# A change to a kernel

A Trainium2 kernel in raw Bass. Each change is traced through the code before it is run; then its result is given, and at the end why.

## The inputs

From the reference program:

~~~python
D_MODEL = 1024
BATCH = 1
SEQ = 1024
DEPTH = 1
RET_HEADS = 4
RET_DK = 128
RET_DV = 128
RET_CHUNK = 128
ROPE_BASE = 10000.0
GDN_HEADS = 4
GDN_DK = 128
GDN_DV = 128
GDN_CHUNK = 64
CONV_K = 4
NSA_HEADS = 8
NSA_GROUPS = 2
NSA_HPG = NSA_HEADS // NSA_GROUPS
NSA_DK = 64
CMP_LEN = 32
CMP_STRIDE = 16
CMP_HIDDEN = 128
SLC_BLOCK = 64
N_SEL = 8
SLC_Q_CHUNK = 64
WIN = 256
WIN_BLOCK = 128
PLE_DIM = 256
ALPHA = (2 * DEPTH) ** 0.25
BETA_INIT = (8 * DEPTH) ** -0.25
NEG = -1e30
BIG = 1e30
EPS = 1e-6
RET_QK = RET_HEADS * RET_DK
RET_V = RET_HEADS * RET_DV
GDN_QKV = GDN_HEADS * (2 * GDN_DK + GDN_DV)
GDN_V = GDN_HEADS * GDN_DV
NSA_Q = NSA_HEADS * NSA_DK
NSA_KV = NSA_GROUPS * NSA_DK
IN_SPLITS = (RET_QK, RET_QK, RET_V, RET_V,
             GDN_QKV, GDN_HEADS, GDN_HEADS, GDN_V,
             NSA_Q, NSA_KV, NSA_KV, NSA_KV, NSA_KV, NSA_KV, NSA_KV, 3 * NSA_HEADS, NSA_Q,
             3 * D_MODEL)
D_IN = sum(IN_SPLITS)
~~~

The reference program's inputs, by name, type and shape:

~~~text
x: float32 [1, 1024, 1024]
p: float32 [1, 1, 1024, 256]
w_in: float32 [1, 1024, 8992]
gdn_conv_w: float32 [1, 4, 1536]
gdn_a_log: float32 [1, 4]
gdn_dt_bias: float32 [1, 4]
gdn_norm_w: float32 [1, 128]
nsa_pe_k: float32 [1, 32, 64]
nsa_pe_v: float32 [1, 32, 64]
nsa_cmp_w1k: float32 [1, 2048, 128]
nsa_cmp_w2k: float32 [1, 128, 64]
nsa_cmp_w1v: float32 [1, 2048, 128]
nsa_cmp_w2v: float32 [1, 128, 64]
w_branch_a: float32 [1, 512, 1024]
w_branch_b: float32 [1, 512, 1024]
w_branch_c: float32 [1, 512, 1024]
w_out: float32 [1, 1024, 1024]
ln_g: float32 [1, 1024]
ln_b: float32 [1, 1024]
w_ple: float32 [1, 256, 1024]
w_ple_gate: float32 [1, 1024, 1024]
~~~

## The kernel

This version passes the check below. Parts that the changes do not touch are left out, as marked.

~~~python
from contextlib import ExitStack
import numpy as np
import concourse.bass as bass
from concourse import mybir
F32 = mybir.dt.float32
F32R = mybir.dt.float32r
ACT = mybir.ActivationFunctionType
ALU = mybir.AluOpType
AX_X = mybir.AxisListType.X
P = 128
S = 1024
D = 1024
NT = S // P
KD = D // P
HALF = 512
UC = 256
UNIT = KD * UC
HEADS = 4
W4 = HEADS * P
CONV_K = 4
LEVELS = 7
NSMALL = 32
# ... lines 23 to 40 left out
ATANH = tuple(range(19, 0, -2))
PREP_ABS, PREP_LOG, PREP_SS, PREP_DVE = 3, 28, 30, 37
NH = 8
DH = 64
NC = 64
CMP_LEN, CMP_STRIDE = 32, 16
N_SEL = 8
AHEAD = 3
STEPS = NT * NH
# ... lines 50 to 56 left out
def orders():
    s_at, s_cmp, at, cmp_at, uses, group = {e: e + 1 for e in range(AHEAD)}, {0: 0}, {}, {0: 0}, AHEAD + 1, 2
    for e in range(STEPS):
# ... lines 60 to 67 left out
        if e % NH == 5 and e // NH < NT - 1:
            cmp_at[e // NH + 1] = group
            group += 2
# ... lines 71 to 79 stand in the diff
    def __init__(self, eng, sem):
        self.eng, self.sem, self.before, self.here = eng, sem, 0, 0
    def step(self, ins):
        ins.then_inc(self.sem, 1)
        self.here += 1
    def wait(self, back=0):
        self.eng.wait_ge(self.sem, self.before + (self.here - back))
    def value(self):
        return self.before + self.here
    def enter(self, i, per):
        assert not isinstance(self.before, tuple)
        self.start = self.before + self.here
        self.before, self.here = i * per + self.start, 0
    def leave(self, turns, per):
        assert self.here == per, (self.here, per)
        self.before, self.here = self.start + turns * per, 0
def build(nc, io, out):
    with ExitStack() as ctx:
        def sb(name, shape, dt=F32):
            return ctx.enter_context(nc.sbuf_tensor(name + "_sb", shape, dt))
        def sem(name):
            return ctx.enter_context(nc.semaphore(name))
        def scratch(name, shape):
            return nc.dram_tensor(name, shape, F32, kind="Internal").ap()
# ... lines 104 to 114 left out
        aux = ctx.enter_context(nc.psum_tensor("aux", [P, 4, HALF], F32))
# ... lines 116 to 119 left out
        w_lo = sb("w_lo", [P, 2, UNIT], F32R)
        stage = sb("stage", [P, 4, HALF])
        vsw = sb("vsw", [P, NT, UC])
        small = sb("small", [P, NT, NSMALL])
        conv_w = sb("conv_w", [P, 12, CONV_K])
        ident = sb("ident", [P, P])
        ones = sb("ones", [P, 1])
        with ExitStack() as at_start:
            p_hi, p_lo, ple_hi, ple_lo = (at_start.enter_context(nc.sbuf_tensor(n, [P, 2, S], F32R))
                                          for n in ("p_hi", "p_lo", "ple_hi", "ple_lo"))
        gdn_ss = sb("gdn_ss", [P, NT, 12])
        with ExitStack() as in_conv:
            def sb_conv(name, shape):
                return in_conv.enter_context(nc.sbuf_tensor(name + "_sb", shape, F32))
            conv_in = sb_conv("conv_in", [P, 2, CONV_K - 1 + S])
            conv_y = sb_conv("conv_y", [P, 2, S])
            gdn_stage = sb_conv("gdn_stage", [P, NT, UC])
            gdn_sq = sb_conv("gdn_sq", [P, NT, UC])
        with ExitStack() as in_ret:
# ... lines 139 to 156 left out
            ret_dm = sb_ret("ret_dm", [P, HEADS])
            ret_std = sb_ret("ret_std", [P, HEADS])
            ret_rstd = sb_ret("ret_rstd", [P, HEADS])
            ret_norm = sb_ret("ret_norm", [P, HEADS, P])
            ret_out = sb_ret("ret_out", [P, 2, HEADS, P])
        beta = sb("beta", [P, NT, HEADS])
        gates = sb("gates", [P, NT, 3 * 8])
        with ExitStack() as in_gdn:
            def sb_gdn(name, *shape):
# ... lines 166 to 182 stand in the diff
            kq_t = sb_gdn("kq_t", HEADS, 2, P)
            q_dt = sb_gdn("q_dt", HEADS, P)
            g_up = sb_gdn("g_up", HEADS, P)
            decay_t = sb_gdn("decay_t", HEADS, P)
            a_t = sb_gdn("a_t", HEADS, 2, P)
            b_t = sb_gdn("b_t", 2, HEADS, P)
            inv = sb_gdn("inv", HEADS, P)
            inv_t = sb_gdn("inv_t", HEADS, P)
            bi = sb_gdn("bi", HEADS, P)
            w_t = sb_gdn("w_t", HEADS, P)
            v_new = sb_gdn("v_new", HEADS, P)
            g_state = sb_gdn("g_state", HEADS, P)
            g_o = sb_gdn("g_o", HEADS, P)
            g_sq = sb_gdn("g_sq", HEADS, P)
            g_ss = sb_gdn("g_ss", HEADS)
            g_std = sb_gdn("g_std", HEADS)
# ... lines 199 to 204 stand in the diff
            k_sw = sb_nsa("k_sw", 2, S)
            kc_t = sb_nsa("kc_t", NC)
# ... lines 207 to 245 left out
        with ExitStack() as in_br:
# ... lines 247 to 251 left out
            m_gate = sb_br("m_gate", [P, 2, 3, HALF])
        with ExitStack() as in_fin:
            def sb_fin(name, shape, dt=F32):
                return in_fin.enter_context(nc.sbuf_tensor(name + "_sb", shape, dt))
# ... lines 256 to 263 stand in the diff
            ln_std = sb_fin("ln_std", [P, 2])
            ln_rstd = sb_fin("ln_rstd", [P, 2])
# ... lines 266 to 280 left out
        small_ready = sem("small_ready")
# ... lines 282 to 284 left out
        turned_freed = sem("turned_freed")
# ... lines 286 to 308 left out
        g_const = sem("g_const")
        prep_act = sem("prep_act")
        prep_dve = sem("prep_dve")
        prep_pe = sem("prep_pe")
# ... lines 313 to 376 left out
        br_taken = sem("br_taken")
        mixed_ready = sem("mixed_ready")
        mixed_hi = sem("mixed_hi")
        mixed_split = sem("mixed_split")
        wo_part = sem("wo_part")
# ... lines 382 to 388 stand in the diff
        out_done = sem("out_done")
        out_taken = sem("out_taken")
# ... lines 391 to 403 left out
        def _(sp):
            def load(n, src):
                sp.dma_start(w_raw[:, n % 2], src).then_inc(raw_loaded[n % 2], 16)
            def store_ple(g):
                for b in range(4):
                    sp.wait_ge(ple_out, 4 * g + b + 1)
                    sp.dma_start(ple_dram[2 * g + b // 2, :, (b % 2) * HALF:(b % 2 + 1) * HALF],
                                 stage[:, b]).then_inc(stored[b], 16)
            load(0, io["first"][0])
            load(1, io["first"][1])
            sp.dma_start(conv_w[:], io["conv_w"]).then_inc(const_loaded, 16)
            sp.dma_start(ident[:], io["ident"]).then_inc(const_loaded, 16)
# ... lines 416 to 420 left out
            def load_weights(u, slot, n_split):
                sp.wait_ge(w_split, n_split)
                sp.dma_start(w_raw[:, slot], one(io["weights"][bass.ds(u, 1)])).then_inc(raw_loaded[slot], 16)
            def load_branch(ct, slot, n_split):
                sp.wait_ge(w_split, n_split)
                sp.dma_start(w_raw[:, slot, 0:UNIT_BR], one(io["w_branch"][bass.ds(ct, 1)])).then_inc(raw_loaded[slot], 16)
            def load_out(n):
                sp.wait_ge(w_split, U_OUT + n - 1)
                sp.dma_start(w_raw[:, n % 2], io["weights"][U_BR + n]).then_inc(raw_loaded[n % 2], 16)
            with sp.Fori(0, (U_MERGE - 2) // 2) as i:
# ... lines 431 to 433 left out
                load_weights(U_MERGE + s, s, U_MERGE - 1 + s)
            for n, c in enumerate((cos_sin, ret_decay, q_decay, k_decay)):
# ... lines 436 to 441 stand in the diff
                    t = 4 * i + q
# ... lines 443 to 448 left out
                    if s == 1:
# ... lines 450 to 458 stand in the diff
                    sp.wait_ge(g_scaled, 3 * t + 3)
# ... lines 460 to 471 left out
            for dst, src in ((w1[:], io["w1"]), (w2[:], io["w2"]),
                             (pe_t[:], io["pe_t"]), (k_sw[:], nsa_dram[6:8].rearrange("c p n -> p c n"))):
                sp.dma_start(dst, src).then_inc(cmp_loaded, 16)
            sp.wait_ge(cmp_kv_done, 1)
            for dst, name in ((causal_wide, "causal_wide"), (win_mask, "win_mask"), (cmp_mask, "cmp_mask"),
                              (row_valid, "row_valid"), (rank_keep, "rank_keep"), (rank_add, "rank_add"),
                              (earlier, "earlier")):
                sp.dma_start(dst[:], io[name]).then_inc(n_const, 16)
# ... lines 480 to 492 left out
            sp.dma_start(ln_gb, io["ln_gb"]).then_inc(ln_loaded, 16)
# ... lines 494 to 497 left out
            def load_gates(ct):
                for h in range(2):
                    sp.wait_ge(mixed_ready, 2 * ct + h + 1)
# ... lines 501 to 510 left out
            for h in range(2):
                load_out(2 + h)
                sp.dma_start(resid[:, :, h * HALF:(h + 1) * HALF], io["x_tok"][:, :, h * HALF:(h + 1) * HALF]).then_inc(
# ... lines 514 to 516 left out
            def load_ple(t, s, h):
                sp.wait_ge(f_used, NT * h + t + 1)
# ... lines 519 to 527 stand in the diff
                    out_stored, 16)
            sp.wait_ge(out_stored, 16 * NT)
# ... lines 530 to 533 left out
        def _(pool):
            def split(u, slot, size=UNIT):
                hi, lo = w_hi[:, slot, 0:size], w_lo[:, slot, 0:size]
                raw = w_raw[:, slot, 0:size]
                pool.tensor_tensor(hi, raw, ones[:].broadcast_to([P, size]), ALU.mult).then_inc(pool_hi, 1)
                pool.wait_ge(pool_hi, u + 1)
                pool.tensor_tensor(lo, raw, hi.bitcast(F32), ALU.subtract).then_inc(w_split, 1)
# ... lines 541 to 583 left out
            with pool.Fori(0, NT // 2) as i:
                for s in range(2):
# ... lines 586 to 590 left out
                    for dst, c, scalars in ((q_d, 0, s_q_dec), (kb_dec, 1, s_k_beta_dec), (v_b, 2, beta_flat),
                                            (k_e, 1, s_k_end)):
                        pool.tensor_tensor(dst[:], g_in[:, c], by_head(scalars, t), ALU.mult).then_inc(g_scaled_pool, 1)
                    pool.wait_ge(g_decay_exp, t + 1)
                    pool.tensor_tensor(decay_t[:], decay_t[:], over_heads(tri[:, 0]), ALU.mult).then_inc(g_decay_ready, 1)
# ... lines 596 to 611 left out
            for n in range(NT):
                if n >= 4:
                    for g in range(2):
# ... lines 615 to 617 left out
                        pool.tensor_tensor(
# ... lines 619 to 621 left out
                            ALU.add).then_inc(mask_ready, 1)
            pool.wait_ge(acc_ready, 4 * U_BR)
            pool.wait_ge(raw_loaded[1], 8 * (U_BR + 8))
            split(U_BR + 1, 1, UNIT_BR)
            with pool.Fori(0, (KD - 2) // 2) as i:
                for s in range(2):
                    pool.wait_ge(br_done, 12 * i + 6 * (s + 1))
                    pool.wait_ge(raw_loaded[s], 16 * i + 8 * (U_BR + 8) + 16)
                    split(2 * i + U_BR + 2 + s, s, UNIT_BR)
            for n in range(2):
                pool.wait_ge(br_done, 6 * (KD - 1 + n))
# ... lines 633 to 641 stand in the diff
            mm = nc.tensor.matmul
            def parts(dst, left_hi, left_lo, right_hi, right_lo, first, last):
                mm(dst, left_hi, right_hi, start=first, stop=False, skip_group_check=True)
                mm(dst, left_hi, right_lo, start=False, stop=False, skip_group_check=True)
                return mm(dst, left_lo, right_hi, start=False, stop=last, skip_group_check=True)
# ... lines 647 to 675 left out
            def turn_unit(g, slot_of=None):
                for c in range(2):
                    pe.wait_ge(silu_done, 2 * g + c + 1)
                    for h in range(2):
                        pe.wait_ge(turned_freed, 4 * g + 2 * c + h + 1)
# ... lines 681 to 750 left out
            def ret_tile(t, s, fill):
# ... lines 752 to 771 left out
                for h in range(HEADS):
                    mm(aux[:, 2, h * P:(h + 1) * P], ret_s[:, h], v[:, h], start=True, stop=False)
                    last = mm(aux[:, 2, h * P:(h + 1) * P], q_start_t[:, h], ret_state[:, h], start=False, stop=True)
                last.then_inc(ret_o_done, 1)
                fill(6)
# ... lines 777 to 798 stand in the diff
                pe.wait_ge(v_ready, t + 1)
                pe.wait_ge(g_state_ready, t + 1)
# ... lines 801 to 805 left out
                mm(acc[:, 2], tri[:, 1], g_up[:].rearrange("p h n -> p (h n)"), start=True, stop=True).then_inc(
# ... lines 807 to 1029 left out
        def _(act):
# ... lines 1031 to 1056 left out
            act.activation(small[:].rearrange("p t n -> p (t n)"), aux[:, 0, 0:NT * NSMALL], ACT.Copy).then_inc(small_ready, 1)
# ... lines 1058 to 1085 left out
            act.sem_inc(conv_done, 2)
            act.sem_inc(gdn_stored, 16)
            conv_unit(0)
            silu_unit(0)
            with act.Fori(0, 5) as g:
# ... lines 1091 to 1093 left out
            def ple_unit(s):
                for b in range(4):
                    cols = pleg_dram[2 * b:2 * b + 2, :, UC * s:UC * (s + 1)]
# ... lines 1097 to 1103 stand in the diff
                act.activation(stage[:, b], acc[:, b % 2], ACT.Copy).then_inc(acc_freed, 1)
                act.wait_ge(acc_freed, bank0 + b + 5)
                act.dma_start(merge_dram[bass.ds(2 * u + b // 2, 1), :, (b % 2) * HALF:(b % 2 + 1) * HALF]
                              .rearrange("o p n -> (o p) n"), stage[:, b]).then_inc(stored[b], 16)
            act.sem_inc(qk_t_ready, 2)
            with act.Fori(0, NT // 4) as i:
                for q in range(4):
                    s = q % 2
                    t = 4 * i + q
                    for n, dst in enumerate((q_t, k_t)):
# ... lines 1114 to 1116 left out
                        act.activation(dst[:].rearrange("p h n -> p (h n)"), acc[:, 2 + n],
# ... lines 1118 to 1120 left out
                    act.activation(ret_std[:], ret_mv[:, :, 1], ACT.Sqrt).then_inc(ret_std_ready, 1)
                    merge_bank(2 * i + q // 2, 2 * s + 1, 8 * i + 4 * (U_MERGE + q // 2), 32 * i + 16 * (22 + q // 2))
                    act.wait_ge(ret_out_ready, t + 3)
                    act.dma_start(oa_dram[:, :, bass.ds(P * t, P)].rearrange("h p n -> p h n"),
# ... lines 1125 to 1142 stand in the diff
                for s in range(2):
                    t = 2 * i + s
# ... lines 1145 to 1154 left out
                    act.activation(flat(decay_t[:]), acc[:, 2], ACT.Exp).then_inc(g_decay_exp, 1)
                    act.wait_ge(g_ss_ready, t + 1)
                    act.activation(g_std[:], g_ss[:], ACT.Sqrt).then_inc(g_std_ready, 1)
# ... lines 1158 to 1165 left out
                    act.activation(flat(w_t[:]), acc[:, 2], ACT.Copy, scale=-1.0).then_inc(w_ready, 1)
# ... lines 1167 to 1176 left out
            act.activation(g_std[:], g_ss[:], ACT.Sqrt).then_inc(g_std_ready, 1)
            act.wait_ge(g_out_ready, NT + 2)
            act.dma_start(ob_dram[:, :, S:].rearrange("h p n -> p h n"), g_out[:, 0]).then_inc(g_stored[0], 16)
            def ple_bank(u, b):
                act.wait_ge(acc_ready, 4 * u + b + 1)
                act.wait_ge(stored[b], 16 * (20 + u - U_PLE0))
                act.activation(stage[:, b], acc[:, b % 2], ACT.Copy).then_inc(acc_freed, 1)
# ... lines 1184 to 1206 left out
            def take_groups_cmp(n):
                for g in range(2):
                    group = GROUP_AT_CMP[n] + g
# ... lines 1210 to 1215 left out
            def take_groups(e):
                total = sum(blocks(e // NH))
                for at in range(0, total, 4):
                    group = GROUP_AT[e] + at // 4
                    if not by_dve(group):
# ... lines 1221 to 1224 left out
                        act.activation(p_t[:, e % 2, at:at + width // P].rearrange("p j n -> p (j n)"),
                                       acc[:, group % 4, 0:width], ACT.Copy).then_inc(pt_taken_act, 1)
# ... lines 1227 to 1255 left out
            with act.Fori(0, KD) as ct:
                for h in range(2):
                    act.wait_ge(gate_loaded[h], 16 * (ct + 1))
                    act.activation(m_gate[:, h], m_gate[:, h], ACT.Sigmoid).then_inc(gate_ready, 1)
            act.wait_ge(br_done, 6 * KD)
            act.wait_ge(mixed_ready, 2 * KD + 2)
            with act.Fori(0, NT) as t:
                act.activation(x_hi[:, :, bass.ds(P * t, P)], mixed[:, :, bass.ds(P * t, P)], ACT.Copy).then_inc(mixed_hi, 1)
            for n in range(2):
# ... lines 1265 to 1273 stand in the diff
                    act.wait_ge(ln_var_ready, 2 * i + s + 1)
                    act.activation(ln_std[:, s:s + 1], ln_var[:, s:s + 1], ACT.Sqrt).then_inc(ln_std_ready, 1)
# ... lines 1276 to 1280 left out
        def _(dve):
            his = first_parts(p_hi, ple_hi, x_hi)
            for n, lo in enumerate(first_parts(p_lo, ple_lo, x_lo)):
# ... lines 1284 to 1286 left out
                for m in range(4 * (n - 2), 4 * (n - 1)) if n >= 2 else ():
# ... lines 1288 to 1290 left out
                    dve.tensor_copy(stage[:, m % 4], aux[:, m % 4]).then_inc(ple_out, 1)
# ... lines 1292 to 1294 left out
            st = Steps(dve, dve_steps)
            def conv(g, c):
# ... lines 1297 to 1299 left out
                for k in range(CONV_K):
# ... lines 1301 to 1303 left out
                    else:
                        st.wait()
                        ins = dve.scalar_tensor_tensor(conv_y[:, c], src, tap, conv_y[:, c], ALU.mult, ALU.add)
                        if k < CONV_K - 1:
                            st.step(ins)
                        else:
                            ins.then_inc(conv_done, 1)
            def stage_unit(g):
                dve.wait_ge(gdn_stored, 16 * g + 16)
                for b in range(4):
                    c, h = b // 2, b % 2
                    dve.wait_ge(turned, 4 * g + b + 5)
                    dve.tensor_copy(gdn_stage[:, 4 * h:4 * h + 4, c * P:(c + 1) * P],
                                    aux[:, b].rearrange("p (j n) -> p j n", j=4)).then_inc(turned_freed, 1)
                dve.wait_ge(turned_freed, 4 * g + 8)
# ... lines 1319 to 1322 left out
                st.wait()
            dve.sem_inc(turned, 4)
            for c in range(2):
                conv(0, c)
            with dve.Fori(0, 5) as g:
                st.enter(g, 7)
                for c in range(2):
                    conv(g + 1, c)
# ... lines 1331 to 1336 stand in the diff
            dve.sem_inc(k_end_ready, 1)
            dve.sem_inc(ret_s_ready, 1)
            dve.sem_inc(ret_normed, 1)
            dve.sem_inc(ret_out_ready, 2)
            dve.sem_inc(ret_s_done, 1)
            for q in ret_stored:
                dve.sem_inc(q, 16)
            dve.wait_ge(ret_const, 16 * 4)
            with dve.Fori(0, NT // 4) as i:
                st.enter(i, 4 * 12)
                for q in range(4):
# ... lines 1348 to 1354 left out
                    st.wait()
                    dve.tensor_tensor(out_qk[:, :, 1], rot_tmp[:, 2], rot_tmp[:, 3], ALU.add).then_inc(rotated, 1)
# ... lines 1357 to 1365 left out
                    st.wait()
# ... lines 1367 to 1370 left out
                    st.wait()
                    st.step(dve.tensor_scalar(mean, mean, 0.5, None, ALU.mult))
                    st.step(dve.scalar_tensor_tensor(ret_dm[:], ret_dm[:], P / 4, ret_dm[:], ALU.mult, ALU.mult))
                    st.wait()
                    st.step(dve.tensor_tensor(var, var, ret_dm[:], ALU.add))
                    st.wait()
                    dve.tensor_scalar(var, var, 1.0 / P, 1e-5, ALU.mult, ALU.add).then_inc(ret_stats_done, 1)
                    dve.wait_ge(ret_kv_done, t + 2)
                    for h in range(HEADS):
                        ins = dve.scalar_tensor_tensor(ret_state[:, h], ret_state[:, h], chunk_decay(h),
                                                       aux[:, 1, h * P:(h + 1) * P], ALU.mult, ALU.add)
                    ins.then_inc(ret_state_ready, 1)
                    dve.wait_ge(ret_std_ready, t + 1)
                    st.step(dve.reciprocal(ret_rstd[:], ret_std[:]))
                    st.wait()
                    dve.wait_ge(ret_o_turned, t + 1)
                    for h in range(HEADS):
                        ins = dve.tensor_scalar(ret_norm[:, h], aux[:, 2, h * P:(h + 1) * P], ret_mv[:, h, 0:1],
                                                ret_rstd[:, h:h + 1], ALU.subtract, ALU.mult)
                    ins.then_inc(ret_normed, 1)
                    dve.wait_ge(ret_o_turned, t + 2)
                    dve.wait_ge(ret_z_loaded[s], 32 * i + 16 * (q // 2 + 1))
                    dve.wait_ge(ret_stored[s], 32 * i + 16 * (q // 2 + 1))
# ... lines 1394 to 1435 stand in the diff
            small_step(dve.tensor_scalar(s_q[:], rn_q[:], float(P) ** -0.5, None, ALU.mult))
            small_step(dve.tensor_tensor(s_q_dec[:], s_q[:], decays[:, 0], ALU.mult))
            small_step(dve.tensor_tensor(s_k_beta[:], rn_k[:], beta_flat, ALU.mult))
            small_step(dve.tensor_tensor(s_k_beta_dec[:], s_k_beta[:], decays[:, 0], ALU.mult))
            small_step(dve.tensor_tensor(s_k_end[:], rn_k[:], decays[:, 1], ALU.mult))
            assert prep.here == PREP_DVE, prep.here
            dve.sem_inc(g_out_ready, 1)
            dve.sem_inc(g_z_loaded, 16)
            for q in g_stored:
                dve.sem_inc(q, 16)
# ... lines 1446 to 1449 left out
            def square(t):
                dve.wait_ge(g_o_ready, t + 1)
                st.step(dve.tensor_tensor(g_sq[:], g_o[:], g_o[:], ALU.mult))
                st.wait()
                st.step(dve.tensor_reduce(g_ss[:], g_sq[:], AX_X, ALU.add))
                st.wait()
                dve.tensor_scalar(g_ss[:], g_ss[:], 1.0 / P, 1e-6, ALU.mult, ALU.add).then_inc(g_ss_ready, 1)
            def normalize(t):
                dve.wait_ge(g_std_ready, t + 1)
                st.step(dve.reciprocal(g_rstd[:], g_std[:]))
                st.wait()
# ... lines 1461 to 1469 left out
            dve.wait_ge(prep_dve, PREP_DVE)
            dve.wait_ge(g_zeroed, 2)
            dve.wait_ge(g_state_ready, 1)
            with dve.Fori(0, NT // 2) as i:
                st.enter(i, 2 * 3)
                for s in range(2):
# ... lines 1476 to 1486 left out
                    for h in range(HEADS):
                        ins = dve.tensor_tensor(
# ... lines 1489 to 1508 left out
                    for h in range(HEADS):
                        ins = dve.scalar_tensor_tensor(g_state[:, h], g_state[:, h], decays[:, 2, bass.ds(HEADS * t + h, 1)],
# ... lines 1511 to 1529 left out
            def take_cmp(n):
# ... lines 1531 to 1534 left out
                for g in range(2):
                    ins = dve.tensor_tensor(cmp_s[:, 4 * g:4 * g + 4], aux[:, g, 0:4 * NC].rearrange("p (h c) -> p h c", h=4),
# ... lines 1537 to 1594 left out
            def scale(e):
                n, g, h = place(e)
                head = 4 * g + h
                dve.wait_ge(exp_done, 2 * (e + 1))
                chained(dve.reciprocal(n_coef[:, e % AHEAD], n_sum[:, e % AHEAD]))
                chained(dve.tensor_tensor(n_coef[:, e % AHEAD], n_coef[:, e % AHEAD], gates[:, n, 3 * head + 1:3 * head + 3], ALU.mult))
                for b, (at, width) in enumerate(zip((0, S), (w * P for w in blocks(n)))):
                    part = scores[:, e % AHEAD, at:at + width]
                    dve.tensor_scalar(part, part, n_coef[:, e % AHEAD, b:b + 1], None, ALU.mult).then_inc(scaled, 1)
            def take_groups_cmp(n):
                for g in range(2):
                    group = GROUP_AT_CMP[n] + g
                    if by_dve(group):
                        dve.wait_ge(pt_turned, group + 1)
                        if n > 0:
                            dve.wait_ge(o_done, NH * (n - 1) + 1)
                        dve.tensor_copy(cmp_pt[0:NC, 4 * g:4 * g + 4].rearrange("p h n -> p (h n)"),
                                        acc[0:NC, group % 4]).then_inc(pt_taken_dve, 1)
            def take_groups(e):
                total = sum(blocks(e // NH))
                for at in range(0, total, 4):
                    group = GROUP_AT[e] + at // 4
                    if by_dve(group):
                        width = min(4, total - at) * P
                        dve.wait_ge(pt_turned, group + 1)
                        if e >= 2:
                            dve.wait_ge(o_done, e - 1)
                        dve.tensor_copy(p_t[:, e % 2, at:at + width // P].rearrange("p j n -> p (j n)"),
                                        acc[:, group % 4, 0:width]).then_inc(pt_taken_dve, 1)
# ... lines 1624 to 1633 left out
            scale_cmp(0)
            take_groups_cmp(0)
# ... lines 1636 to 1646 stand in the diff
                    take_cmp(n + 1)
                if n < NT - 1 and h == 1:
# ... lines 1649 to 1651 left out
                if N_SEL * DH // P <= n + 1 < NT and h in (3, 4):
                    select(n + 1, h - 3)
# ... lines 1654 to 1665 stand in the diff
                fs.enter(ct, 2)
                for h in range(2):
                    dve.wait_ge(gate_ready, 2 * ct + h + 1)
                    for b in range(3):
                        dve.wait_ge(br_done, 6 * ct + 3 * h + b + 1)
                        src = (acc if 3 * h + b < 4 else aux)[:, (3 * h + b) % 4]
                        dve.tensor_tensor(m_gate[:, h, 2 - b], m_gate[:, h, 2 - b], src, ALU.mult).then_inc(br_taken, 1)
                    dst = mixed[:, bass.ds(ct, 1), h * HALF:(h + 1) * HALF].rearrange("p o n -> p (o n)")
                    dve.wait_ge(br_taken, 6 * ct + 3 * h + 3 + 6)
                    fs.step(dve.tensor_tensor(dst, m_gate[:, h, 0], m_gate[:, h, 1], ALU.add))
                    fs.wait()
                    dve.tensor_tensor(dst, dst, m_gate[:, h, 2], ALU.add).then_inc(mixed_ready, 1)
# ... lines 1678 to 1683 left out
            def half_tile(t, h):
                return resid[:, bass.ds(t, 1), h * HALF:(h + 1) * HALF].rearrange("p o n -> p (o n)")
            def residual(t, s, h):
                dve.wait_ge(f_prod, t + 1 + NT * h)
                dve.scalar_tensor_tensor(half_tile(t, h), half_tile(t, h), ALPHA, f_gate[:, s], ALU.mult,
                                         ALU.add).then_inc(f_used, 1)
# ... lines 1690 to 1710 stand in the diff
                dve.wait_ge(out_done, NT + t + 1)
                bank = (acc if t < 4 else aux)[:, t % 4]
                dve.tensor_tensor(half_tile(t, 1), half_tile(t, 1), bank, ALU.add).then_inc(out_taken, 1)
                dve.wait_ge(out_taken, NT + t + 1)
                fs.step(dve.bn_stats(ln_stats[:, t, 1], half_tile(t, 1)))
                fs.wait()
                fs.step(dve.bn_aggr(ln_mv[:, s], ln_stats[:, t]))
                fs.wait()
                if t >= 2:
                    dve.wait_ge(ln_std_ready, t - 1)
                dve.tensor_scalar(ln_var[:, s:s + 1], ln_mv[:, s, 1:2], 1e-5, None, ALU.add).then_inc(ln_var_ready, 1)
# ... lines 1722 to 1725 left out
                fs.wait()
                dve.scalar_tensor_tensor(tile, tile, ln_rstd[:, s:s + 1], ln_gb[:, 1], ALU.mult, ALU.add).then_inc(ln_done, 1)
# ... lines 1728 to 1756 left out
def ret_tables():
    pos = np.arange(P, dtype=np.float32)
    lg = np.array([log_decay(h) for h in range(HEADS)], np.float32)
    scale = np.float32(P ** -0.5)
# ... lines 1761 to 1776 left out
def layout(x, p, w_in, gdn_conv_w, w_ple, gdn_a_log, gdn_dt_bias, gdn_norm_w, w_ple_gate,
# ... lines 1778 to 1786 left out
    small = np.zeros((D, UC), w.dtype)
# ... lines 1788 to 1813 left out
def kernel(**inputs):
# ... lines 1815 to 1818 left out
    io = {n: nc.dram_tensor(n, a.shape, mybir.dt.from_np(a.dtype), kind="ExternalInput").ap() for n, a in arrays.items()}
# ... lines 1820 to 1823 left out
~~~

## The check

Each version is built for the chip and then run in the instruction-level simulator with its race detector on. The run must end, and the outputs must be finite and agree with the reference within bounds. A version can fail by a data race, a semaphore race, a deadlock, NaN or inf, wrong values, a read of memory that it has not written, or a refusal by the build. The simulator fills memory that was never written with NaN and refuses most reads of bytes that still belong to an earlier tile.

## Change 1, to the kernel above

~~~diff
--- before.py
+++ after.py
@@ -71,9 +71,9 @@
     return s_at, s_cmp, at, cmp_at, uses, group
 S_AT, S_AT_CMP, GROUP_AT, GROUP_AT_CMP, S_END, GROUP_END = orders()
 def by_dve(group):
-    return group % 3 == 0
+    return group % 5 == 0
 def dve_before(group):
-    return -(-group // 3)
+    return -(-group // 5)
 def act_before(group):
     return group - dve_before(group)
 class Steps:
@@ -166,17 +166,6 @@
                 return in_gdn.enter_context(nc.sbuf_tensor(name + "_sb", [P, *shape], F32))
             g_in = sb_gdn("g_in", 3, HEADS, P)
             g_z = sb_gdn("g_z", HEADS, P)
-            tri = sb_gdn("tri", 3, P)
-            level_masks = sb_gdn("level_masks", LEVELS, P)
-            dt_bias = sb_gdn("dt_bias", HEADS)
-            a_log = sb_gdn("a_log", HEADS)
-            norm_w = sb_gdn("norm_w", 1)
-            (ga, gy, gs, gs2, gpoly, g_log, rn_q, rn_k, s_q, s_q_dec, s_k_beta, s_k_beta_dec,
-             s_k_end) = (sb_gdn(n, NT * HEADS) for n in (
-                 "ga gy gs gs2 gpoly g_log rn_q rn_k s_q s_q_dec s_k_beta s_k_beta_dec s_k_end".split()))
-            ea = sb_gdn("ea", HEADS)
-            decays = sb_gdn("decays", 3, NT * HEADS)
-            beta_flat = beta[:].rearrange("p t h -> p (t h)")
             k_n, k_b, q_n, q_d, kb_dec, k_e, v_b = (sb_gdn(n, HEADS, P) for n in (
                 "k_n k_b q_n q_d kb_dec k_e v_b".split()))
             k_nt = sb_gdn("k_nt", HEADS, P)
@@ -199,6 +188,17 @@
             g_rstd = sb_gdn("g_rstd", HEADS)
             g_on = sb_gdn("g_on", HEADS, P)
             g_out = sb_gdn("g_out", 2, HEADS, P)
+            tri = sb_gdn("tri", 3, P)
+            level_masks = sb_gdn("level_masks", LEVELS, P)
+            dt_bias = sb_gdn("dt_bias", HEADS)
+            a_log = sb_gdn("a_log", HEADS)
+            norm_w = sb_gdn("norm_w", 1)
+            (ga, gy, gs, gs2, gpoly, g_log, rn_q, rn_k, s_q, s_q_dec, s_k_beta, s_k_beta_dec,
+             s_k_end) = (sb_gdn(n, NT * HEADS) for n in (
+                 "ga gy gs gs2 gpoly g_log rn_q rn_k s_q s_q_dec s_k_beta s_k_beta_dec s_k_end".split()))
+            ea = sb_gdn("ea", HEADS)
+            decays = sb_gdn("decays", 3, NT * HEADS)
+            beta_flat = beta[:].rearrange("p t h -> p (t h)")
         with ExitStack() as in_nsa:
             def sb_nsa(name, *shape):
                 return in_nsa.enter_context(nc.sbuf_tensor(name + "_sb", [P, *shape], F32))
@@ -256,8 +256,8 @@
             resid = sb_fin("resid", [P, NT, D])
             wo_hi = sb_fin("wo_hi", [P, 2, UNIT], F32R)
             wo_lo = sb_fin("wo_lo", [P, 2, UNIT], F32R)
-            f_gate = sb_fin("f_gate", [P, 2, HALF])
-            f_ple = sb_fin("f_ple", [P, 2, HALF])
+            f_gate = sb_fin("f_gate", [P, 4, HALF])
+            f_ple = stage
             ln_stats = sb_fin("ln_stats", [P, NT, 2, 6])
             ln_mv = sb_fin("ln_mv", [P, 2, 2])
             ln_var = sb_fin("ln_var", [P, 2])
@@ -382,7 +382,7 @@
         wo_split = sem("wo_split")
         ln_loaded = sem("ln_loaded")
         x_loaded = [sem("x_loaded0"), sem("x_loaded1")]
-        f_loaded = [sem("f_loaded0"), sem("f_loaded1")]
+        f_loaded = [sem(f"f_loaded{i}") for i in range(4)]
         f_sigmoid = sem("f_sigmoid")
         f_prod = sem("f_prod")
         f_used = sem("f_used")
@@ -436,6 +436,9 @@
                 if n == 0:
                     sp.wait_ge(gdn_stored, 16 * 7)
                 sp.dma_start(c[:], io[("cos_sin", "ret_decay", "q_decay", "k_decay")[n]]).then_inc(ret_const, 16)
+            for dst, name in ((dt_bias, "dt_bias"), (a_log, "a_log"), (tri, "tri"), (level_masks, "level_masks"),
+                              (norm_w, "norm_w")):
+                sp.dma_start(dst[:], io[name]).then_inc(g_const, 16)
             with sp.Fori(0, NT // 4) as i:
                 for q in range(4):
                     s = q % 2
@@ -450,9 +453,6 @@
                         load_weights(2 * i + U_MERGE + 2 + q // 2, q // 2, 2 * i + U_MERGE + 1 + q // 2)
             for q in range(2):
                 sp.wait_ge(ret_stored[q], 16 * 5)
-            for dst, name in ((tri, "tri"), (level_masks, "level_masks"), (dt_bias, "dt_bias"), (a_log, "a_log"),
-                              (norm_w, "norm_w")):
-                sp.dma_start(dst[:], io[name]).then_inc(g_const, 16)
             with sp.Fori(0, NT // 2) as i:
                 for s in range(2):
                     t = 2 * i + s
@@ -519,9 +519,9 @@
                 for dst, src in ((f_gate, pleg_dram), (f_ple, ple_dram)):
                     sp.dma_start(dst[:, s], one(src[bass.ds(t, 1), :, h * HALF:(h + 1) * HALF])).then_inc(f_loaded[s], 16)
             for h in range(2):
-                with sp.Fori(0, NT // 2) as i:
-                    for s in range(2):
-                        load_ple(2 * i + s, s, h)
+                with sp.Fori(0, NT // 4) as i:
+                    for s in range(4):
+                        load_ple(4 * i + s, s, h)
             with sp.Fori(0, NT) as t:
                 sp.wait_ge(ln_done, t + 1)
                 sp.dma_start(out[0, bass.ds(P * t, P), :], resid[:, bass.ds(t, 1), :].rearrange("p o n -> p (o n)")).then_inc(
@@ -633,9 +633,9 @@
                 pool.wait_ge(raw_loaded[n], 8 * (U_OUT + 8))
                 split(U_OUT + n, n)
             for h in range(2):
-                with pool.Fori(0, NT // 2) as i:
-                    for s in range(2):
-                        pool.wait_ge(f_sigmoid, 2 * i + s + 1 + NT * h)
+                with pool.Fori(0, NT // 4) as i:
+                    for s in range(4):
+                        pool.wait_ge(f_sigmoid, 4 * i + s + 1 + NT * h)
                         pool.tensor_tensor(f_gate[:, s], f_gate[:, s], f_ple[:, s], ALU.mult).then_inc(f_prod, 1)
         @block.tensor
         def _(pe):
@@ -777,22 +777,23 @@
                 pe.wait_ge(ret_normed, t + 2)
                 pe.wait_ge(ret_out_ready, t + 2)
                 turn(aux[:, 3], ret_norm, ident[:]).then_inc(ret_o_turned, 1)
+            pe.wait_ge(turned_freed, 4 * 6 + 4)
+            pe.wait_ge(g_const, 16 * 5)
+            pe.wait_ge(prep_dve, PREP_LOG)
+            for n in range(3):
+                last = mm(aux[:, 0, n * 32:(n + 1) * 32], tri[:, n], g_log[:], start=True, stop=True)
+            last.then_inc(prep_pe, 1)
             pe.sem_inc(ret_o_done, 2)
             pe.sem_inc(ret_kv_done, 1)
             pe.sem_inc(qk_turned, 2)
             pe.sem_inc(ret_o_turned, 1)
             pe.wait_ge(acc_freed, 4 * U_MERGE + 4)
-            pe.wait_ge(turned_freed, 4 * 6 + 4)
+            pe.wait_ge(prep_act, 5)
             with pe.Fori(0, NT // 4) as i:
                 for q in range(4):
                     if q % 2 == 0:
                         filler = Filler(2 * i + U_MERGE + q // 2, q // 2, 8 * i + 4 * (U_MERGE + q // 2))
                     ret_tile(4 * i + q, q % 2, filler.fill)
-            pe.wait_ge(g_const, 16 * 5)
-            pe.wait_ge(prep_dve, PREP_LOG)
-            for n in range(3):
-                last = mm(aux[:, 0, n * 32:(n + 1) * 32], tri[:, n], g_log[:], start=True, stop=True)
-            last.then_inc(prep_pe, 1)
             def gdn_tile(t, s, fill):
                 pe.wait_ge(g_scaled, 3 * t + 6)
                 pe.wait_ge(g_scaled_pool, 5 * t + 7)
@@ -1097,7 +1098,19 @@
                     to_stage(4 * (U_PLE0 + s), b, ACT.Copy, 16 * (20 + s), cols.rearrange("t p n -> p t n"))
             ple_unit(0)
             store_unit(5)
+            act.wait_ge(small_ready, 1)
+            act.activation(beta[:], small[:, :, 0:4], ACT.Sigmoid).then_inc(prep_act, 1)
+            act.activation(gates[:], small[:, :, 8:32], ACT.Sigmoid).then_inc(prep_act, 1)
+            act.wait_ge(prep_dve, PREP_ABS)
+            act.activation(gy[:], gy[:], ACT.Exp, scale=-1.0).then_inc(prep_act, 1)
+            act.wait_ge(g_const, 16 * 5)
+            act.activation(ea[:], a_log[:], ACT.Exp).then_inc(prep_act, 1)
             ple_unit(1)
+            act.wait_ge(prep_pe, 1)
+            act.activation(decays[:].rearrange("p c n -> p (c n)"), aux[:, 0, 0:96], ACT.Exp).then_inc(prep_act, 1)
+            act.wait_ge(prep_dve, PREP_SS)
+            act.activation(rn_q[:], rn_q[:], ACT.Sqrt).then_inc(prep_act, 1)
+            act.activation(rn_k[:], rn_k[:], ACT.Sqrt).then_inc(prep_act, 1)
             def merge_bank(u, b, bank0, stores):
                 act.wait_ge(acc_ready, bank0 + b + 1)
                 act.wait_ge(stored[b], stores)
@@ -1125,18 +1138,6 @@
                                   ret_out[:, s]).then_inc(ret_stored[s], 16)
             for s in range(2):
                 act.wait_ge(ret_stored[s], 16 * 5)
-            act.wait_ge(small_ready, 1)
-            act.activation(beta[:], small[:, :, 0:4], ACT.Sigmoid).then_inc(prep_act, 1)
-            act.activation(gates[:], small[:, :, 8:32], ACT.Sigmoid).then_inc(prep_act, 1)
-            act.wait_ge(prep_dve, PREP_ABS)
-            act.activation(gy[:], gy[:], ACT.Exp, scale=-1.0).then_inc(prep_act, 1)
-            act.wait_ge(g_const, 16 * 5)
-            act.activation(ea[:], a_log[:], ACT.Exp).then_inc(prep_act, 1)
-            act.wait_ge(prep_pe, 1)
-            act.activation(decays[:].rearrange("p c n -> p (c n)"), aux[:, 0, 0:96], ACT.Exp).then_inc(prep_act, 1)
-            act.wait_ge(prep_dve, PREP_SS)
-            act.activation(rn_q[:], rn_q[:], ACT.Sqrt).then_inc(prep_act, 1)
-            act.activation(rn_k[:], rn_k[:], ACT.Sqrt).then_inc(prep_act, 1)
             act.sem_inc(v_ready, 1)
             act.sem_inc(g_o_ready, 1)
             with act.Fori(0, NT // 2) as i:
@@ -1265,9 +1266,9 @@
                 act.wait_ge(raw_loaded[n], 8 * (U_OUT + 2 + 8))
                 act.activation(wo_hi[:, n], w_raw[:, n], ACT.Copy).then_inc(wo_part, 1)
             for h in range(2):
-                with act.Fori(0, NT // 2) as i:
-                    for s in range(2):
-                        act.wait_ge(f_loaded[s], 32 * i + 32 * (h * NT // 2 + 1))
+                with act.Fori(0, NT // 4) as i:
+                    for s in range(4):
+                        act.wait_ge(f_loaded[s], 32 * i + 32 * (h * NT // 4 + 1))
                         act.activation(f_gate[:, s], f_gate[:, s], ACT.Sigmoid).then_inc(f_sigmoid, 1)
             with act.Fori(0, NT // 2) as i:
                 for s in range(2):
@@ -1331,6 +1332,39 @@
                 stage_unit(g)
                 st.leave(5, 7)
             stage_unit(5)
+            st.wait()
+            prep = Steps(dve, prep_dve)
+            def small_step(ins):
+                prep.step(ins)
+                prep.wait()
+            def tiles(x):
+                return x.rearrange("p (t h) -> p t h", h=HEADS)
+            def over_tiles(x):
+                return x.rearrange("p (o h) -> p o h", o=1).broadcast_to([P, NT, HEADS])
+            dve.wait_ge(g_const, 16 * 5)
+            dve.wait_ge(small_ready, 1)
+            small_step(dve.tensor_tensor(tiles(ga[:]), small[:, :, 4:8], over_tiles(dt_bias[:]), ALU.add))
+            small_step(dve.tensor_scalar(gs[:], ga[:], -1.0, None, ALU.mult))
+            small_step(dve.tensor_tensor(gy[:], ga[:], gs[:], ALU.max))
+            assert prep.here == PREP_ABS
+            dve.wait_ge(prep_act, 3)
+            small_step(dve.tensor_scalar(gs[:], gy[:], 2.0, None, ALU.add))
+            small_step(dve.reciprocal(gs[:], gs[:]))
+            small_step(dve.tensor_tensor(gs[:], gs[:], gy[:], ALU.mult))
+            small_step(dve.tensor_tensor(gs2[:], gs[:], gs[:], ALU.mult))
+            small_step(dve.tensor_scalar(gpoly[:], gs2[:], 1.0 / ATANH[0], 1.0 / ATANH[1], ALU.mult, ALU.add))
+            for n in ATANH[2:]:
+                small_step(dve.tensor_tensor(gpoly[:], gpoly[:], gs2[:], ALU.mult))
+                small_step(dve.tensor_scalar(gpoly[:], gpoly[:], 1.0 / n, None, ALU.add))
+            small_step(dve.scalar_tensor_tensor(gpoly[:], gpoly[:], 2.0, gs[:], ALU.mult, ALU.mult))
+            small_step(dve.scalar_tensor_tensor(gpoly[:], ga[:], 0.0, gpoly[:], ALU.max, ALU.add))
+            dve.wait_ge(prep_act, 4)
+            small_step(dve.tensor_scalar(ea[:], ea[:], -1.0, None, ALU.mult))
+            small_step(dve.tensor_tensor(tiles(g_log[:]), tiles(gpoly[:]), over_tiles(ea[:]), ALU.mult))
+            assert prep.here == PREP_LOG, prep.here
+            small_step(dve.tensor_scalar(tiles(rn_q[:]), gdn_ss[:, :, 0:4], 1e-6, None, ALU.add))
+            small_step(dve.tensor_scalar(tiles(rn_k[:]), gdn_ss[:, :, 4:8], 1e-6, None, ALU.add))
+            assert prep.here == PREP_SS, prep.here
             dve.memset(ret_state[:], 0.0).then_inc(ret_state_ready, 1)
             dve.sem_inc(rotated, 1)
             dve.sem_inc(q_start_ready, 1)
@@ -1394,42 +1428,10 @@
                     dve.tensor_tensor(ret_out[:, s].rearrange("p h n -> p (h n)"), aux[:, 3],
                                       ret_z[:, s].rearrange("p h n -> p (h n)"), ALU.mult).then_inc(ret_out_ready, 1)
                 st.leave(NT // 4, 4 * 12)
-            prep = Steps(dve, prep_dve)
-            def small_step(ins):
-                prep.step(ins)
-                prep.wait()
-            def tiles(x):
-                return x.rearrange("p (t h) -> p t h", h=HEADS)
-            def over_tiles(x):
-                return x.rearrange("p (o h) -> p o h", o=1).broadcast_to([P, NT, HEADS])
             for q in range(2):
                 dve.wait_ge(ret_stored[q], 16 * 5)
-            dve.wait_ge(g_const, 16 * 5)
             dve.sem_inc(g_scaled, 3)
             dve.sem_inc(g_scaled_pool, 5)
-            dve.wait_ge(small_ready, 1)
-            small_step(dve.tensor_tensor(tiles(ga[:]), small[:, :, 4:8], over_tiles(dt_bias[:]), ALU.add))
-            small_step(dve.tensor_scalar(gs[:], ga[:], -1.0, None, ALU.mult))
-            small_step(dve.tensor_tensor(gy[:], ga[:], gs[:], ALU.max))
-            assert prep.here == PREP_ABS
-            dve.wait_ge(prep_act, 3)
-            small_step(dve.tensor_scalar(gs[:], gy[:], 2.0, None, ALU.add))
-            small_step(dve.reciprocal(gs[:], gs[:]))
-            small_step(dve.tensor_tensor(gs[:], gs[:], gy[:], ALU.mult))
-            small_step(dve.tensor_tensor(gs2[:], gs[:], gs[:], ALU.mult))
-            small_step(dve.tensor_scalar(gpoly[:], gs2[:], 1.0 / ATANH[0], 1.0 / ATANH[1], ALU.mult, ALU.add))
-            for n in ATANH[2:]:
-                small_step(dve.tensor_tensor(gpoly[:], gpoly[:], gs2[:], ALU.mult))
-                small_step(dve.tensor_scalar(gpoly[:], gpoly[:], 1.0 / n, None, ALU.add))
-            small_step(dve.scalar_tensor_tensor(gpoly[:], gpoly[:], 2.0, gs[:], ALU.mult, ALU.mult))
-            small_step(dve.scalar_tensor_tensor(gpoly[:], ga[:], 0.0, gpoly[:], ALU.max, ALU.add))
-            dve.wait_ge(prep_act, 4)
-            small_step(dve.tensor_scalar(ea[:], ea[:], -1.0, None, ALU.mult))
-            small_step(dve.tensor_tensor(tiles(g_log[:]), tiles(gpoly[:]), over_tiles(ea[:]), ALU.mult))
-            assert prep.here == PREP_LOG, prep.here
-            small_step(dve.tensor_scalar(tiles(rn_q[:]), gdn_ss[:, :, 0:4], 1e-6, None, ALU.add))
-            small_step(dve.tensor_scalar(tiles(rn_k[:]), gdn_ss[:, :, 4:8], 1e-6, None, ALU.add))
-            assert prep.here == PREP_SS, prep.here
             dve.wait_ge(prep_act, 7)
             small_step(dve.reciprocal(rn_q[:], rn_q[:]))
             small_step(dve.reciprocal(rn_k[:], rn_k[:]))
@@ -1636,11 +1638,11 @@
             scale(0)
             for e in range(STEPS):
                 n, h = e // NH, e % NH
+                if e + 1 < STEPS:
+                    scale(e + 1)
                 take_groups(e)
                 if h == 0 and n > 0:
                     gate_tile(n - 1)
-                if e + 1 < STEPS:
-                    scale(e + 1)
                 if e + AHEAD < STEPS:
                     take(e + AHEAD)
                 if n < NT - 1 and h == 0:
@@ -1654,12 +1656,12 @@
                 if n < NT - 1 and h == 5:
                     take_groups_cmp(n + 1)
             gate_tile(NT - 1)
+            dve.sem_inc(mixed_ready, 2)
+            dve.sem_inc(br_taken, 6)
             for j in range(KB):
                 dve.wait_ge(o_hi, j + 1)
                 hi, lo = mixer_part(j, x_hi, oc_hi), mixer_part(j, x_lo, oc_lo)
                 dve.tensor_tensor(lo, mixed[:, j % (2 * HEADS)], hi.bitcast(F32), ALU.subtract).then_inc(o_split, 1)
-            dve.sem_inc(mixed_ready, 2)
-            dve.sem_inc(br_taken, 6)
             dve.wait_ge(o_split, KB)
             fs = Steps(dve, fin_steps)
             with dve.Fori(0, KD) as ct:
@@ -1690,21 +1692,21 @@
             for n in range(2):
                 dve.wait_ge(wo_part, n + 1)
                 dve.tensor_tensor(wo_lo[:, n], w_raw[:, n], wo_hi[:, n].bitcast(F32), ALU.subtract).then_inc(wo_split, 1)
-            dve.sem_inc(f_used, 2)
+            dve.sem_inc(f_used, 4)
             dve.wait_ge(x_loaded[0], 16)
-            with dve.Fori(0, NT // 2) as i:
-                for s in range(2):
-                    residual(2 * i + s, s, 0)
+            with dve.Fori(0, NT // 4) as i:
+                for s in range(4):
+                    residual(4 * i + s, s, 0)
+            dve.wait_ge(f_used, NT + 4)
             dve.wait_ge(x_loaded[1], 16)
             for t in range(NT):
-                dve.wait_ge(f_used, NT + 2)
-                residual(t, t % 2, 1)
                 dve.wait_ge(out_done, t + 1)
                 bank = (acc if t < 4 else aux)[:, t % 4]
                 dve.tensor_tensor(half_tile(t, 0), half_tile(t, 0), bank, ALU.add).then_inc(out_taken, 1)
                 dve.wait_ge(out_taken, t + 1)
                 fs.step(dve.bn_stats(ln_stats[:, t, 0], half_tile(t, 0)))
-            dve.wait_ge(f_used, 2 * NT + 2)
+                residual(t, t % 4, 1)
+            dve.wait_ge(f_used, 2 * NT + 4)
             dve.wait_ge(ln_loaded, 16)
             for t in range(NT):
                 s = t % 2
~~~

### Trace

1. Hunks in order.
- `by_dve`, `dve_before`: divisor 3 becomes 5; which engine drains each `acc` group.
- `in_gdn`: `tri` … `decays` are allocated after `g_out`.
- `in_fin`: `f_gate` gets 4 slots; `f_ple` becomes `stage`.
- `f_loaded`: 4 semaphores.
- SP: the five `g_const` loads go before the retention loop, in a new order.
- SP, Pool, ACT: final gate loops run 4 slots.
- PE: the three `tri` matmuls into `aux[:, 0]` go before retention; a wait on `prep_act` 5 is added.
- ACT: seven prep activations go before retention, writing `beta`, `gates`, `gy`, `ea`, `decays`, `rn_q`, `rn_k`.
- DVE: prep steps 1 to 30 go before retention.
- DVE: `scale(e + 1)` goes before `take_groups(e)`.
- DVE: the `mixed_ready` and `br_taken` increments go before the `o_split` loop.
- DVE: residual loops use 4 slots, the priming is 4, and the waits are 4-based.

2. Group split. `dve_before(group)` is ceil(group/5). Groups 0, 5, 10 belong to DVE: `dve_before(1)` = 1, `dve_before(5)` = 1, `dve_before(6)` = 2. `act_before` is the remainder. Both takers test the same `by_dve`, so each group has exactly one taker. The counts agree at the first, middle and last groups.

3. Final slots. `load_ple` waits `f_used >= NT*h + t + 1`. With priming 4, t=0 needs 1. t=4 needs 5, which is residual 0 done (4+1), the last user of slot 0. h=1, t=0 needs 9, which is residual 4 done, again slot 0. h=1, t=7 needs 16, which is 4+8+4: residual 3 of h=1, slot 3. ACT: each slot gets 32 per load. h=0, i=0 waits 32; h=0, i=1 waits 64; h=1, i=0 waits 32*(2+1) = 96; h=1, i=1 waits 128. Pool waits `f_sigmoid` 1 to 8, then 9 to 16. All match.

4. Does the residual order hold on DVE? `f_used >= NT + 4` = 12 means all eight h=0 residuals are complete before the bank adds on half 0. The h=1 residuals are covered by 20 = 2*8+4 before half 1 is used. The Trainium skill (VectorE, DRAIN section) warns that same-engine read-after-write needs a semaphore; these waits supply it.

5. `f_ple = stage`: shape [P, 4, HALF] in F32, four slots, as indexed. `stage` was last read by stores counted on `stored[b]`. SP loads it only after `f_used` is primed, at the end of the mixing phase. The waits that cover the merge and PLE stores before that are in left-out lines. No fault shows in what is printed. Space: `f_gate` grows 4096 bytes per partition and the old `f_ple` gives up 4096, so it nets to zero.

6. Does early prep deadlock? ACT finishes `ple_unit(0)` and `store_unit(5)`, does `beta` and `gates`, then waits `PREP_ABS` = 3. DVE reaches 3 after `stage_unit(5)`, given `g_const` 80. SP issues those loads after `gdn_stored` 16*7, which `store_unit(5)` appears to complete before ACT blocks (its body is left out). ACT then gives `prep_act` 3 and 4, and DVE reaches `PREP_LOG`: 3 + 5 + 2*8 + 2 + 2 = 28. It goes on to 30 unaided. PE's matmuls need 28 and give `prep_pe` 1. ACT does `ple_unit(1)` before waiting on that, so PE's unit is drained first. PE waits `prep_act` 5, which is the exp that reads `aux[:, 0]`, so retention cannot overwrite that bank early. There is no cycle among the printed lines.

7. Where do the moved buffers live? `in_conv`, `in_ret` and `in_gdn` each close before the next opens, so they reuse addresses. Call the address after `gdn_ss` B. `in_conv` spans B to about B + 8216 + 3*8192 = B + 32792. The `in_gdn` items ahead of `tri` sum to 6144 + 2048 + 14336 + 2048 + 4096 + 6144 + 4096 + 4096 + 16384 + 48 + 2048 + 4096 = 65584 bytes. With 896 ahead of them, `tri` starts near B + 66480. That clears the conv buffers. The length of `in_ret` is partly left out, but putting these buffers last plainly aims above it.

8. The same question for `beta` and `gates`, which the moved activations also write. They are not in `in_gdn`. They are allocated by
`beta = sb("beta", [P, NT, HEADS])`
`gates = sb("gates", [P, NT, 3 * 8])`
after the `in_ret` block has closed, and the diff does not move them. They take 128 + 768 = 896 bytes at the freed base, B to B + 896. That is where `conv_in` began and where the first `in_ret` buffers lie. The placement was sound while ACT ran `act.wait_ge(ret_stored[s], 16 * 5)` first, since retention was finished by then.

9. Following it: ACT now issues
`act.activation(beta[:], small[:, :, 0:4], ACT.Sigmoid)`
after `small_ready` 1, before any retention tile. The names of the first `in_ret` buffers are in left-out lines 139 to 156, but some retention buffer occupies B. If it is a table such as `cos_sin`, SP's DMA, `sp.dma_start(c[:], …).then_inc(ret_const, 16)`, waits for `gdn_stored` 16*7. ACT's two writes have no wait on `ret_const`, and SP has no wait on `prep_act`, so the two writes are unordered. If it is a tile buffer such as `q_t` or a loaded `ret_z`, the retention loop writes it while `beta` and `gates` are supposed to survive to the gdn and NSA phases. `beta` is next read through `beta_flat` and by Pool's `v_b`, and `gates` by `scale_cmp` and `scale`.

10. Could an unrelated wait order all of it? DVE's prep waits `prep_act` 3 and 4, so DVE's own retention writes come after `beta`. PE waits 5. SP does not wait on ACT's prep before `ret_const`. Even on an ordered schedule, the bytes are overwritten by retention and `beta` is destroyed, giving wrong values. No placement of an `in_ret` buffer at B comes out clean unless nothing writes it after ACT's activation and nothing reads it.

11. `scale(e + 1)` before `take_groups(e)`: scale writes scores slot (e+1)%3 and the groups of e came from slot e%3, so they are disjoint. Scale waits `exp_done` 2(e+2). If ACT takes e's groups before that exp, PE must turn them. A step has at most 11 blocks under these counts, or 3 groups, against 4 `acc` slots, so no wait on DVE's take closes a cycle. The exact ACT order is left out.

12. `dve.sem_inc(mixed_ready, 2)` and `dve.sem_inc(br_taken, 6)` now follow `gate_tile(NT - 1)` directly. The PSUM page says a sequencer-only increment may fire before earlier engine work completes, and the `o_split` loop no longer stands ahead of it. Through `mixed_ready`, SP may load `m_gate` while late NSA buffers are in use. Whether they overlap, or other waits cover it, is in left-out lines. This is a second possible race.

13. Weighing: the slot arithmetic and the prep chain hold. The firm fault is `beta` and `gates`, written before the retention phase on bytes of `in_ret`. It is met early, beside SP's constant loads and the retention buffers. The detector should report a data race before outputs are compared; wrong values are the fallback if the accesses turn out ordered.

Verdict before the run: it fails with a data race (chance of passing: 10 in 100).

### Result

The version read memory that it had not written, or went out of bounds.

~~~text
RuntimeError: Attempt to read data for sbuf tensor beta_sb (id: 47) accessed memory that's potentially conflicting with
  - ret_in_sb (line 140, 
~~~

## Trying a fix

Steps 8 and 9 found this fault. The message, cut after "line 140,", names a read of `beta_sb` (id 47) conflicting with `ret_in_sb`, the retention buffer sharing the freed base. `beta` and `gates` need bytes outside every earlier closed stack.

~~~diff
--- before.py
+++ after.py
@@ -125,4 +125,6 @@
         ident = sb("ident", [P, P])
         ones = sb("ones", [P, 1])
+        beta = sb("beta", [P, NT, HEADS])
+        gates = sb("gates", [P, NT, 3 * 8])
         with ExitStack() as at_start:
             p_hi, p_lo, ple_hi, ple_lo = (at_start.enter_context(nc.sbuf_tensor(n, [P, 2, S], F32R))
@@ -160,6 +162,4 @@
             ret_norm = sb_ret("ret_norm", [P, HEADS, P])
             ret_out = sb_ret("ret_out", [P, 2, HEADS, P])
-        beta = sb("beta", [P, NT, HEADS])
-        gates = sb("gates", [P, NT, 3 * 8])
         with ExitStack() as in_gdn:
             def sb_gdn(name, *shape):
~~~

The 896 bytes now precede `at_start`, so no phase buffer shares them. The start of `in_gdn` and everything after it stays put, while `at_start`, `gdn_ss`, `in_conv` and `in_ret` rise by 896. The tail of `in_ret` likely still ends below `tri`, but its length is left out. Reuse of the bytes of `tri` in the NSA phase, and the earlier `mixed_ready` and `br_taken` increments, could show as a second fault. Chance of passing: 73 in 100.

The patched version passed the check.

The run confirms the move of both allocations; `beta` and `gates` were moved together, so neither is proven alone. The patched version was not run on a chip. The patch cures the fault, adds no wait and gives up no part of the change. The cause's "outside every earlier closed stack" asks too much: `gdn_ss` already lies on freed `at_start` bytes. The forecasts on the tail of `in_ret` and on the reuse of the bytes of `tri` rest on left-out lines.

## Why change 1 failed

The check decides the case: it refuses most reads of bytes that belong to another tile. The overlap comes from the code, since both tensors were allocated after the `in_ret` block had closed. The refused read is likely DVE's post-loop use of `beta_flat`. Before the change ACT ran `act.wait_ge(ret_stored[s], 16 * 5)` first, so retention was over when `beta` was written. A chip has no such refusal, and `beta` would hold retention data there (not run).

The trace in hindsight. Steps 8 to 10 reached the right lines. Step 13 went wrong: it ranked an unordered pair of writes first and kept only wrong values as fallback, without testing the overlap against the check's own sentence that it "refuses most reads of bytes that still belong to an earlier tile". Step 10 had already written that the bytes "are overwritten by retention and `beta` is destroyed". The run reported no race between ACT and SP.

Step 13 also had the fault met early, while the message names a read of `beta`, and the first read of `beta` in the printed code comes after the retention loop.

Step 9 gave `cos_sin`, `q_t` and `ret_z` only as examples of the buffer; the message names `ret_in`. Step 11's "at most 11 blocks" has no printed definition of `blocks` under it. Step 12's second race stands on lines that the patched version keeps, and that version passed the race detector. This settles nothing for a chip.

To carry over. When writes are moved ahead of a phase, check where their tensor is allocated: one declared after that phase's `ExitStack` closes may share its bytes, unless enough is allocated ahead of it. Where it does, and the phase writes those bytes after the moved write, the value is lost and this check refuses most later reads of it, even if every semaphore count is right.
